# A change to a kernel

A Trainium2 kernel in Tile for eight cores. Each change is traced through the code before it is run; then its result is given, and at the end why.

## The inputs

From the reference program:

~~~python
D_MODEL = 1024
BATCH = 1
SEQ = 512
DEPTH = 1
HEAD_DIM = 64
N_HEADS_FOX = 8
N_HEADS_DIL = 8
D_FOX = N_HEADS_FOX * HEAD_DIM
D_DIL = N_HEADS_DIL * HEAD_DIM
D_MIX = D_FOX + D_DIL
D_PROJ = 3 * D_FOX + 3 * D_DIL + N_HEADS_FOX
DIL_PATTERNS = ((128, 1), (512, 4), (2048, 16))
BLOCK = 128
ROPE_THETA = 10000.0
N_GROUPS = 4
EXPERTS_PER_GROUP = 8
N_EXPERTS = N_GROUPS * EXPERTS_PER_GROUP
TOP_K_INNER = 2
D_EXPERT = 512
EPS = 1e-6
NEG = -1e30
FORGET_BIAS_INIT = 3.0
kernel_name = "hymba_fox_dilated_hmoe_block"
_drawn_inputs = setup_float32
def setup_float32(seed: int = 0) -> dict:
    key = jax.random.key(0)
    ks = jax.random.split(key, 20)
    f32 = jnp.float32
    def nrm(k, shape, scale):
        return jax.random.normal(k, shape, f32) * scale
    def gain(k, shape):
        return 1.0 + 0.02 * jax.random.normal(k, shape, f32)
    return {
        "x": jax.random.normal(ks[0], (BATCH, SEQ, D_MODEL), f32),
        "norm_mix": gain(ks[1], (DEPTH, D_MODEL)),
        "w_in": nrm(ks[2], (DEPTH, D_MODEL, D_PROJ), D_MODEL ** -0.5),
        "b_forget": FORGET_BIAS_INIT + 0.1 * jax.random.normal(ks[3], (DEPTH, N_HEADS_FOX), f32),
        "q_norm_fox": gain(ks[4], (DEPTH, HEAD_DIM)),
        "k_norm_fox": gain(ks[5], (DEPTH, HEAD_DIM)),
        "q_norm_dil": gain(ks[6], (DEPTH, HEAD_DIM)),
        "k_norm_dil": gain(ks[7], (DEPTH, HEAD_DIM)),
        "out_norm_fox": gain(ks[8], (DEPTH, D_FOX)),
        "out_norm_dil": gain(ks[9], (DEPTH, D_DIL)),
        "w_out": nrm(ks[10], (DEPTH, D_MIX, D_MODEL), D_MIX ** -0.5),
        "norm_ffn": gain(ks[11], (DEPTH, D_MODEL)),
        "w_router_group": nrm(ks[12], (DEPTH, D_MODEL, N_GROUPS), D_MODEL ** -0.5),
        "b_router_group": nrm(ks[13], (DEPTH, N_GROUPS), 0.01),
        "w_router_expert": nrm(ks[14], (DEPTH, N_GROUPS, D_MODEL, EXPERTS_PER_GROUP), D_MODEL ** -0.5),
        "b_router_expert": nrm(ks[15], (DEPTH, N_GROUPS, EXPERTS_PER_GROUP), 0.01),
        "w_gate": nrm(ks[16], (DEPTH, N_EXPERTS, D_MODEL, D_EXPERT), D_MODEL ** -0.5),
        "w_up": nrm(ks[17], (DEPTH, N_EXPERTS, D_MODEL, D_EXPERT), D_MODEL ** -0.5),
        "w_down": nrm(ks[18], (DEPTH, N_EXPERTS, D_EXPERT, D_MODEL), D_EXPERT ** -0.5),
    }
def setup_float32(seed=0):
    import zlib
    import numpy as np
    out = dict(_drawn_inputs(seed))
    spreads = {}
    factors = {'q_norm_fox': 10.724,
     'k_norm_fox': 3.373,
     'q_norm_dil': 3.165,
     'k_norm_dil': 3.597,
     'out_norm_dil': 9.021,
     'b_router_group': 29.127,
     'b_router_expert': 25.109,
     'out_norm_fox': 7.506,
     'norm_ffn': 5.72}
    for name, (base, spread) in spreads.items():
        noise = np.random.default_rng([zlib.crc32(name.encode()), seed]).standard_normal(out[name].shape)
        drawn = base * np.exp(spread * noise) if base else spread * noise
        out[name] = __import__('jax').numpy.asarray(drawn.astype(out[name].dtype))
    for name, factor in factors.items():
        out[name] = (out[name] * factor).astype(out[name].dtype)
    return out
def setup_inputs():
    return {k: jnp.asarray(v).astype(jnp.bfloat16) for k, v in setup_float32(0).items()}
~~~

## The kernel

This version passes the check below. Parts that the changes do not touch are left out, as marked.

~~~python
import numpy as np
import ml_dtypes
import concourse.bass as bass
import concourse.tile as tile
from concourse import mybir
F32 = mybir.dt.float32
BF16 = mybir.dt.bfloat16
FP16 = mybir.dt.float16
I32 = mybir.dt.int32
ALU = mybir.AluOpType
ACTF = mybir.ActivationFunctionType
AX = mybir.AxisListType
EPS = 1e-6
CAP = 64
ENG = mybir.EngineType
GROUPS = [list(range(8))]
def input_shard_spec():
    ax = ("core_a", "core_b", "hbm")
    return {
        "w_gate": (None, ax, None, None),
        "w_up": (None, ax, None, None),
        "w_down": (None, ax, None, None),
        "b_forget": (None, ax),
    }
# ... lines 25 to 28 left out
    def block(delta):
        d = delta * 128 + p - c
        m = ((d >= 0) & (d <= 128)).astype(np.float64) + ((d >= 0) & (d % 4 == 0)) + ((d >= 0) & (d % 16 == 0))
        return np.where(m > 0, np.log(np.maximum(m, 1)), neg).astype(np.float32)
    bd = np.concatenate([block(3), block(2), block(1), block(0)], axis=1)
# ... lines 34 to 49 left out
def kernel(tc, ins, outs):
# ... lines 51 to 55 left out
    b16_dram = nc.inline_tensor(b16_np, "tabb")
    def ts(o, i, s1, op0, s2=None, op1=ALU.bypass, eng=None, **kw):
        return (eng or nc.vector).tensor_scalar(out=o, in0=i, scalar1=s1, scalar2=s2, op0=op0, op1=op1, **kw)
    def tt(o, a, b, op, eng=None):
        return (eng or nc.vector).tensor_tensor(out=o, in0=a, in1=b, op=op)
    def stt(o, a, s, b, op0, op1, **kw):
        return nc.vector.scalar_tensor_tensor(out=o, in0=a, scalar=s, in1=b, op0=op0, op1=op1, **kw)
    def act(o, i, f, **kw):
        return nc.scalar.activation(out=o, in_=i, func=f, **kw)
    def zipped(*lists):
        n = max(len(x) for x in lists)
        for i in range(n):
            for x in lists:
                for f in x[i * len(x) // n:(i + 1) * len(x) // n]:
                    f()
    with (
        tc.sbuf_pool(name="const", bufs=1) as cst,
        tc.sbuf_pool(name="wts", bufs=1) as wts,
        tc.sbuf_pool(name="work", bufs=1) as wk,
        tc.psum_pool(name="ps", bufs=2) as pp,
        tc.manual_schedule(engines={ENG.PE, ENG.Activation, ENG.DVE, ENG.Pool, ENG.SP}),
    ):
        def psum(tag, dt=F32, cols=512):
            return pp.tile([128, cols], dt, tag=tag, name="ps_" + tag)
        def rsqrt(dst, src, scale, eps, n, np_=128, tag=""):
            m = wk.tile([128, n], F32, name="rs_m" + tag)[:np_]
            y = wk.tile([128, n], F32, name="rs_y" + tag)[:np_]
            a = wk.tile([128, n], F32, name="rs_a" + tag)[:np_]
            return [
                lambda: ts(m, src, scale, ALU.mult, eps, ALU.add),
                lambda: ts(y.bitcast(I32), m.bitcast(I32), -0.5, ALU.mult, float(0x5F1FFFF9), ALU.add),
                lambda: tt(a, y, y, ALU.mult),
                lambda: stt(a, a, -0.703952253, m, ALU.mult, ALU.mult),
                lambda: stt(y, a, 0.703952253 * 2.38924456, y, ALU.add, ALU.mult),
                lambda: tt(a, y, y, ALU.mult),
                lambda: stt(a, a, -0.5, m, ALU.mult, ALU.mult),
                lambda: stt(dst, a, 1.5, y, ALU.add, ALU.mult),
            ]
        pid_v = nc.vector.partition_id()
        early = tc.sbuf_pool(name="early", bufs=1)
        ep = early.__enter__()
        x_sb = ep.tile([128, 4, 1024], BF16, name="x_sb")
        xv = ins["x"][0]
        for t in range(4):
            (nc.sync if t > 1 else nc.scalar).dma_start(out=x_sb[:, t, :], in_=xv[t * 128:(t + 1) * 128, :])
        pid_s = nc.sync.partition_id()
        warm = cst.tile([128, 1], F32, name="warm")
        nc.vector.memset(warm[:], 0.0)
        lf = wk.tile([128, 8], F32, name="lf")
        nc.vector.memset(lf[:, 4:5], 0.0)
        nc.scalar.preload_act_table_set("natural_log_exp_and_others")
        w_sb = ep.tile([128, 8, 385], BF16, name="w_sb")
        wv = ins["w_in"][0]
        for g in range(2):
            src = wv[:, g * 1536:(g + 1) * 1536].rearrange("(p k) (j h c) -> p k j h c", p=128, j=3, h=8)
            dst = w_sb[:, :, 0:384].rearrange("p k (j g c) -> p k j g c", j=3, g=2)
            for j in range(3):
                nc.sync.dma_start(out=dst[:, :, j, g, :], in_=src[:, :, j, bass.ds(pid_s, 1), :].rearrange("p k h c -> p k (h c)"))
        nc.sync.dma_start(out=w_sb[:, :, 384:385], in_=wv[:, 3072:3080].rearrange("(p k) h -> p k h", p=128)[:, :, bass.ds(pid_s, 1)])
        tabb = cst.tile([128, b16_np.shape[1]], BF16, name="tabb_sb")
        nc.gpsimd.dma_start(out=tabb[:], in_=b16_dram[:, :])
        gmix = cst.tile([128, 8], BF16, name="gmix")
        nc.gpsimd.dma_start(out=gmix[:], in_=ins["norm_mix"][0].rearrange("(p k) -> p k", p=128))
        gqk = cst.tile([128, 4, 64], BF16, name="gqk")
        for i, n in enumerate(["q_norm_fox", "q_norm_dil", "k_norm_fox", "k_norm_dil"]):
            nc.gpsimd.dma_start(out=gqk[:, i, :], in_=ins[n][0].partition_broadcast(128))
        bfor = cst.tile([128, 1], BF16, name="bfor")
        nc.gpsimd.dma_start(out=bfor[:], in_=ins["b_forget"][0].partition_broadcast(128))
        rope_t = cst.tile([128, 512], F32, name="rope_t")
        nc.sync.dma_start(out=rope_t[:], in_=rope_dram[:, :])
        tabf = cst.tile([128, f32_np.shape[1]], F32, name="tabf_sb")
        nc.sync.dma_start(out=tabf[:], in_=f32_dram[:, :])
        wo = []
        for i, (r0, nr) in enumerate([(0, 2), (2, 2), (4, 1), (5, 1), (6, 1), (7, 1)]):
            w_ = wts.tile([128, nr, 1024], BF16, name=f"wo{i}")
            for g in range(2):
                lo = g * 512 + r0 * 64
                nc.sync.dma_start(out=w_[g * 64:(g + 1) * 64], in_=ins["w_out"][0][lo:lo + nr * 64, :].rearrange("(r p) d -> p r d", p=64))
            wo += [w_[:, r] for r in range(nr)]
        xr = cst.tile([128, 512], BF16, name="xr")
        xt = xv.rearrange("(t s p) d -> s t p d", t=4, s=8)
        for hf in range(2):
            for t in range(4):
                nc.sync.dma_start(
                    out=xr[hf * 64 + t * 16:hf * 64 + (t + 1) * 16, :],
                    in_=xt[bass.ds(pid_s, 1), t, :, hf * 512:(hf + 1) * 512].rearrange("s p d -> (s p) d"),
                )
        ones_f = cst.tile([128, 128], F32, name="ones_f")
        nc.gpsimd.memset(ones_f[:], 1.0)
        ident_h = cst.tile([128, 128], FP16, name="ident_h")
        nc.gpsimd.tensor_copy(ident_h[:], tabb[:, 0:128])
        gqk_f = cst.tile([128, 4, 64], F32, name="gqk_f")
        ts(gqk_f[:, 0:2, :], gqk[:, 0:2, :], 0.125, ALU.mult, eng=nc.gpsimd)
        nc.gpsimd.tensor_copy(gqk_f[:, 2:4, :], gqk[:, 2:4, :])
        bfor_f = cst.tile([128, 1], F32, name="bfor_f")
        nc.gpsimd.tensor_copy(bfor_f[:], bfor[:])
        rg = ep.tile([128, 4, 2, 2, 64], F32, name="rg")
        ropev = rope_t[:].rearrange("p (t s c) -> p t s c", t=4, s=2)
        gd = gqk_f[:].rearrange("p (a b) c -> p a b c", b=2)[:, :, 1, :]
        tt(gqk_f[:, 0, :], gqk_f[:, 0, :], gqk_f[:, 2, :], ALU.mult, nc.gpsimd)
        for ts_ in (slice(0, 1), slice(1, 4)):
            n = ts_.stop - ts_.start
            tt(rg[:, ts_, 0], ropev[:, ts_, 0, :].unsqueeze(2).to_broadcast([128, n, 2, 64]), gd.unsqueeze(1).to_broadcast([128, n, 2, 64]), ALU.mult, nc.gpsimd)
            for hf in range(2):
                o, s_ = slice(hf * 32, hf * 32 + 32), slice(32 - hf * 32, 64 - hf * 32)
                tt(rg[:, ts_, 1, :, o], ropev[:, ts_, 1, o].unsqueeze(2).to_broadcast([128, n, 2, 32]), gd[:, :, s_].unsqueeze(1).to_broadcast([128, n, 2, 32]), ALU.mult, nc.gpsimd)
        gout = cst.tile([128, 8], BF16, name="gout")
        nc.gpsimd.dma_start(out=gout[0:64, :], in_=ins["out_norm_fox"][0].rearrange("(r p) -> p r", p=64))
        nc.gpsimd.dma_start(out=gout[64:128, :], in_=ins["out_norm_dil"][0].rearrange("(r p) -> p r", p=64))
        gffn = cst.tile([128, 512], BF16, name="gffn")
        for hf in range(2):
            nc.gpsimd.dma_start(out=gffn[hf * 64:(hf + 1) * 64, :], in_=ins["norm_ffn"][0][hf * 512:(hf + 1) * 512].partition_broadcast(64))
        gfr = cst.tile([128, 8], BF16, name="gfr")
        nc.gpsimd.dma_start(out=gfr[:].rearrange("p (q b) -> p q b", q=4), in_=ins["norm_ffn"][0].rearrange("(q p b) -> p q b", q=4, p=128))
        wr = cst.tile([128, 5, 4, 16], BF16, name="wr")
        nc.gpsimd.dma_start(out=wr[:, 4, :, 0:8], in_=ins["w_router_group"][0].rearrange("(q p b) g -> p q (b g)", q=4, p=128))
        for g in range(4):
            nc.gpsimd.dma_start(out=wr[:, g], in_=ins["w_router_expert"][0][g].rearrange("(q p b) e -> p q (b e)", q=4, p=128))
        br = cst.tile([64, 36], BF16, name="br")
        nc.gpsimd.dma_start(out=br[:, 0:4], in_=ins["b_router_group"][0].partition_broadcast(64))
        nc.gpsimd.dma_start(out=br[:, 4:36], in_=ins["b_router_expert"][0].rearrange("g e -> (g e)").partition_broadcast(64))
        wg, wu, wd = [], [], []
        LOADS = []
        for e in range(4):
            g_ = wts.tile([128, 8, 512], BF16, name=f"wg{e}")
            u_ = wts.tile([128, 8, 512], BF16, name=f"wu{e}")
            d_ = wts.tile([128, 4, 1024], BF16, name=f"wd{e}")
            LOADS.append((g_, ins["w_gate"][0][e]))
            LOADS.append((u_, ins["w_up"][0][e]))
            LOADS.append((d_, ins["w_down"][0][e]))
            wg.append(g_)
            wu.append(u_)
            wd.append(d_)
        def load_weights(lo, hi, hold=False):
            for i in range(lo, hi):
                w_, src = LOADS[i]
                if hold and i == lo:
                    nc.vector.memset(w_[0:1, 0, 0:1], 0.0)
                nc.sync.dma_start(out=w_[:], in_=src.rearrange("(k p) f -> p k f", p=128))
        load_weights(0, 5)
        ident = tabf[:, 0:128]
        pair_f = tabf[:, 128:256]
        tri_f = tabf[:, 256:384]
        bias_d = tabf[:, 384:896]
        ident_b = tabb[:, 0:128]
        tri_b = tabb[:, 128:256]
        ones_b = tabb[:, 256:384]
        iota_b = tabb[:, 384:384 + CAP]
        cmask_b = tabb[:, 384 + CAP:512 + CAP]
        own_b = tabb[:, 512 + CAP:768 + CAP].rearrange("p (t c) -> p t c", t=4)
        gout_f = cst.tile([128, 8], F32, name="gout_f")
        nc.gpsimd.tensor_copy(gout_f[:], gout[:])
        gfr_f = cst.tile([128, 8], F32, name="gfr_f")
        nc.gpsimd.tensor_copy(gfr_f[:], gfr[:])
        wr_f = cst.tile([128, 8, 36], F32, name="wr_f")
        wrv = wr_f[:].rearrange("p (q b) z -> p q b z", q=4)
        gfv = gfr_f[:].rearrange("p (q b) -> p q b", q=4).unsqueeze(3)
        tt(wrv[:, :, :, 0:4], wr[:, 4, :, 0:8].rearrange("p q (b g) -> p q b g", b=2), gfv.to_broadcast([128, 4, 2, 4]), ALU.mult, nc.gpsimd)
        for g in range(4):
            tt(wrv[:, :, :, 4 + g * 8:12 + g * 8], wr[:, g].rearrange("p q (b e) -> p q b e", b=2), gfv.to_broadcast([128, 4, 2, 8]), ALU.mult, nc.gpsimd)
        br_f = cst.tile([64, 36], F32, name="br_f")
        nc.gpsimd.tensor_copy(br_f[:], br[:])
        ssx = wk.tile([128, 4], F32, name="ssx")
        junk = wk.tile([128, 1024], BF16, name="junk")
        junk2 = wk.tile([128, 1024], BF16, name="junk2")
        gmix_f = cst.tile([128, 8], F32, name="gmix_f")
        def ssx_dve(t):
            nc.vector.tensor_tensor_reduce(out=junk2[:], in0=x_sb[:, t, :], in1=x_sb[:, t, :], scale=1.0, scalar=0.0, op0=ALU.mult, op1=ALU.add, accum_out=ssx[:, t:t + 1])
        ssx_dve(0)
        nc.vector.tensor_copy(gmix_f[:], gmix[:])
        ssx_dve(2)
        ssx_dve(3)
        act(junk[:], x_sb[:, 1, :], ACTF.Square, accum_out=ssx[:, 1:2])
        rx = wk.tile([128, 4], F32, name="rx")
        epsx = wk.tile([128, 4], F32, name="epsx")
        xh = ep.tile([128, 8, 512], BF16, name="xh")
        xl = ep.tile([128, 8, 512], BF16, name="xl")
        xs = x_sb[:].rearrange("p t (c k) -> p t k c", k=8)
        XT = []
        for k2 in range(4):
            pt = psum("ac"[k2 % 2], BF16, 1024)
            XT.append(pt)
        for t in (0, 2, 1, 3):
# ... lines 239 to 245 left out
        vv = wk.tile([128, 4, 2, 64], F32, name="vv")
        fz = wk.tile([128, 4], F32, name="fz")
        F = ep.tile([128, 4, 4, 64], F32, name="F")
        H = ep.tile([128, 4, 640], FP16, name="H")
        T = ep.tile([128, 4, 5, 128], FP16, name="T")
        ssq = wk.tile([128, 4, 4], F32, name="ssq")
        rqk = wk.tile([128, 4, 4], F32, name="rqk")
        o_sb = wk.tile([128, 4, 130], F32, name="o_sb")
        ncum = ep.tile([128, 512], F32, name="ncum")
        PS, QN, AT = {}, {}, {}
        def project(t):
            ps = PS[t] = psum("bd"[t % 2])
            for k in (0, 2, 4, 6, 1, 3, 5, 7):
                nc.tensor.matmul(ps[:, 0:385], lhsT=xh[:, k, t * 128:(t + 1) * 128], rhs=w_sb[:, k, :], start=(k == 0), stop=False)
            for k in (0, 2, 4, 6, 1, 3, 5, 7):
                nc.tensor.matmul(ps[:, 0:385], lhsT=xl[:, k, t * 128:(t + 1) * 128], rhs=w_sb[:, k, :], start=False, stop=(k == 7))
        def squares(t):
            QN[t] = ep.tile([128, 4, 64], F32, name=f"qn{t}", tag="qn", bufs=2)
            act(QN[t][:].rearrange("p j c -> p (j c)"), PS[t][:, 0:256], ACTF.Square)
        def evac(t):
            act(fz[:, t:t + 1], PS[t][:, 384:385], ACTF.Copy, scale=rx[:, t:t + 1])
            act(vv[:, t], PS[t][:, 256:384], ACTF.Copy, scale=rx[:, t:t + 1])
        def chain(t):
            return [
                lambda: nc.vector.tensor_reduce(out=ssq[:, t, :], in_=QN[t][:], axis=AX.X, op=ALU.add),
            ] + rsqrt(rqk[:, t, :], ssq[:, t, :], 1.0 / 64, epsx[:, t:t + 1], 4, tag=f"q{t}")
        def views(t):
            f = F[:, t]
            fd = f.rearrange("p (a b) c -> p a b c", b=2)[:, :, 1, :]
            h_ = H[:, t]
            qhi = h_[:, 0:384].rearrange("p (a b) -> p a b", b=192)[:, :, 0:64]
            khi = h_[:, 256:512].rearrange("p (a d c) -> p a d c", a=2, d=2)
            return f, fd, h_, qhi, khi
        def pre(t):
            f, fd, h_, qhi, khi = views(t)
            pd = PS[t][:, 0:256].rearrange("p (a b c) -> p a b c", a=2, b=2)[:, :, 1, :]
            t1 = ep.tile([128, 2, 64], F32, name=f"t1{t}", tag="t1", bufs=2)
            t2 = ep.tile([128, 2, 64], F32, name=f"t2{t}", tag="t2", bufs=2)
            def rot(hf):
                o = slice(hf * 32, hf * 32 + 32)
                s = slice(32 - hf * 32, 64 - hf * 32)
                tt(t2[:, :, o], pd[:, :, s], rg[:, t, 1, :, o], ALU.mult)
# ... lines 288 to 294 left out
        def raw_k(t):
            nc.scalar.copy(F[:, t, 2, :], PS[t][:, 128:192])
        def post(t):
            f, fd, h_, qhi, khi = views(t)
            return [
                lambda: tt(f, f, rqk[:, t, :].unsqueeze(2).to_broadcast([128, 4, 64]), ALU.mult),
                lambda: (k_hi(t), nc.vector.tensor_copy(qhi, f[:, 0:2, :])),
                lambda: tt(h_[:, 64:192].rearrange("p (a c) -> p a c", a=2), f[:, 0:2, :], qhi, ALU.subtract),
                lambda: tt(h_[:, 512:640].rearrange("p (a c) -> p a c", a=2), f[:, 2:4, :], khi[:, :, 0, :], ALU.subtract),
            ]
        def k_hi(t):
            f, fd, h_, qhi, khi = views(t)
            nc.scalar.copy(khi, f[:, 2:4, :].unsqueeze(2).to_broadcast([128, 2, 2, 64]))
        def flip(t, copy):
            pt = psum("a", FP16, 1024)
            for j in range(5):
                nc.tensor.transpose(pt[:, j * 128:(j + 1) * 128], H[:, t, j * 128:(j + 1) * 128], ident_h[:])
            copy(T[:, t].rearrange("p j c -> p (j c)"), pt[:, 0:640])
        def score(t, g):
            n = (t + 1) * 128
            ps = psum("b")
            psv = ps[:, 0:n].rearrange("p (t c) -> p t c", c=128)
            rows = slice(g * 64, g * 64 + 64)
            nc.tensor.matmul(psv, lhsT=T[:, t, g, :], rhs=T[:, 0:t + 1, 2 + g, :], start=True, stop=False)
            nc.tensor.matmul(psv, lhsT=T[rows, t, g, :], rhs=T[rows, 0:t + 1, 4, :], start=False, stop=(g == 1))
            if g == 0:
                nc.tensor.matmul(ps[:, n - 128:n], lhsT=ident_b, rhs=cmask_b, start=False, stop=True)
            AT[t, g] = [ps]
        def lowest(t, g):
            n = (t + 1) * 128
            ps = AT[t, g][0]
            bias = bias_d[:, 512 - n:512] if g else ncum[:, 0:n]
            s = ep.tile([128, 512], F32, name=f"s{g}{t}", tag="s", bufs=3)
            mn = wk.tile([128, 1], F32, name=f"mn{g}{t}")
            nc.vector.tensor_tensor_reduce(out=s[:, 0:n], in0=ps[:, 0:n], in1=bias, scale=-1.0, scalar=3e38, op0=ALU.add, op1=ALU.min, accum_out=mn[:])
            AT[t, g] += [s, mn]
        def expo(t, g):
            n = (t + 1) * 128
            _, s, mn = AT[t, g]
            l = wk.tile([128, 1], F32, name=f"l{g}{t}")
            act(s[:, 0:n], s[:, 0:n], ACTF.Exp, scale=-1.0, bias=mn[:], accum_out=l[:])
            AT[t, g] += [l]
        def flip_p(t, g, copy):
            n = (t + 1) * 128
            s = AT[t, g][1]
            pt = psum("c")
            for k in range(t + 1):
                nc.tensor.transpose(pt[:, k * 128:(k + 1) * 128], s[:, k * 128:(k + 1) * 128], ident)
            pT = ep.tile([128, 512], F32, name=f"pT{g}{t}", tag="pT", bufs=2)
            copy(pT[:, 0:n], pt[:, 0:n])
            AT[t, g] += [pT]
        def pv(t, g):
            pT = AT[t, g][4]
            po = psum("d")
            for k in range(t + 1):
                nc.tensor.matmul(po[:, 0:64], lhsT=pT[:, k * 128:(k + 1) * 128], rhs=vv[:, k, g, :], start=(k == 0), stop=(k == t))
            AT[t, g] += [po]
        def out_o(t, g):
            l, po = AT[t, g][3], AT[t, g][5]
            o_ = o_sb[:, t, g * 64:(g + 1) * 64]
            rl = wk.tile([128, 1], F32, name=f"rl{g}{t}")
            nc.vector.reciprocal(rl[:], l[:])
            ts(o_, po[:, 0:64], rl[:], ALU.mult)
            nc.vector.tensor_tensor_reduce(out=junk2[:, 0:64], in0=o_, in1=o_, scale=1.0, scalar=0.0, op0=ALU.mult, op1=ALU.add, accum_out=o_sb[:, t, 128 + g:129 + g])
        def stir(n, tag="a"):
            pj = psum(tag)
            for i in range(n):
                nc.tensor.matmul(pj[:], lhsT=ident_b, rhs=tabb[:, 0:512], start=True, stop=True)
        z = wk.tile([128, 4], F32, name="z")
        az = wk.tile([128, 4], F32, name="az")
        def gate_in():
            ts(z[:], fz[:], bfor_f[:], ALU.add)
            stt(az[:], z[:], -1.0, z[:], ALU.mult, ALU.max)
        def gate_log():
            act(az[:], az[:], ACTF.Exp, scale=-1.0)
            act(az[:], az[:], ACTF.Ln, bias=1.0)
        def gate_out():
            def add(t):
                tt(lf[:, 5 + t:6 + t], lf[:, 4 + t:5 + t], lf[:, t:t + 1], ALU.add)
            return [lambda: stt(lf[:, 0:4], z[:], 0.0, az[:], ALU.min, ALU.subtract), lambda: add(0), lambda: add(1), lambda: add(2)]
        def cumulate():
            pc = psum("a")
            for t in range(4):
                c_ = pc[:, t * 128:(t + 1) * 128]
                nc.tensor.matmul(c_, lhsT=lf[:, t:t + 1].to_broadcast([128, 128]), rhs=tri_f, start=True, stop=(t == 0))
                if t:
                    nc.tensor.matmul(c_, lhsT=lf[:, 4 + t:5 + t].to_broadcast([128, 128]), rhs=ones_f[:], start=False, stop=True)
            return lambda: act(ncum[:], pc[:], ACTF.Copy, scale=-1.0)
        V, S = nc.vector.tensor_copy, nc.scalar.copy
        def run(*lists):
            zipped(*lists)
        def wait(n):
            return [lambda: None] * n
        def run(*lists):
            zipped(*lists)
        def wait(n):
            return [lambda: None] * n
# ... lines 392 to 444 left out
        for i in range(len(seq) + 1):
# ... lines 446 to 452 left out
            if i + 2 < len(seq):
                expo(*seq[i + 2])
            stir(1)
            if i:
                out_o(*seq[i - 1])
        early.__exit__(None, None, None)
        late = tc.sbuf_pool(name="late", bufs=1, reuse_waits="tile")
        lp = late.__enter__()
        ob = lp.tile([64, 8, 130], F32, name="ob")
        with tc.collective(replica_groups=GROUPS, shared_outs=[ob[:]], sems=1, stream="o") as cc:
            (recv,) = cc.sems
            inc = cc.remote_dma_broadcast_einops(
                ob[:], o_sb[:], remote_sem=recv, rearrange="R (S p) t f -> S (t p) R f", sizes={"S": 8, "p": 16})
            cc.wait_inc(recv, inc, acquire=[ob[:]])
        pw = [psum("b"), psum("d")]
        for c in range(2):
            for hf in range(2):
                nc.tensor.matmul(pw[c][hf * 64:(hf + 1) * 64, 0:256], lhsT=ident_b[:, hf * 64:(hf + 1) * 64], rhs=xr[:, c * 256:(c + 1) * 256], start=True, stop=False, skip_group_check=True)
        stir(14)
        sso = wk.tile([64, 2], F32, name="sso")
        nc.vector.tensor_reduce(out=sso[:], in_=ob[:, :, 128:130].rearrange("p r g -> p g r"), axis=AX.X, op=ALU.add)
        load_weights(5, 8, hold=True)
        rso = wk.tile([64, 2], F32, name="rso")
        for f in rsqrt(rso[:], sso[:], 1.0 / 512, EPS, 2, 64, tag="o"):
            f()
        oT = lp.tile([128, 8, 64], F32, name="oT")
        o_hi = lp.tile([128, 8, 64], FP16, name="o_hi")
        o_lo = lp.tile([128, 8, 64], FP16, name="o_lo")
        for q in range(2):
            r_ = slice(q * 4, q * 4 + 4)
            ts(ob[:, r_, 0:64], ob[:, r_, 0:64], rso[:, 0:1], ALU.mult)
            act(ob[:, r_, 64:128], ob[:, r_, 64:128], ACTF.Copy, scale=rso[:, 1:2])
        PO = []
        for q in range(2):
            pt = psum("a")
            PO.append(pt)
            for r in range(4):
                nc.tensor.transpose(pt[:, r * 64:(r + 1) * 64], ob[:, q * 4 + r, 0:128], ident[0:64, 0:64])
        for q in range(2):
            r_ = slice(q * 4, q * 4 + 4)
            tt(oT[:, r_], PO[q][:, 0:256].rearrange("p (r c) -> p r c", r=4), gout_f[:, r_].unsqueeze(2).to_broadcast([128, 4, 64]), ALU.mult)
            S(o_hi[:, r_], oT[:, r_])
            tt(o_lo[:, r_], oT[:, r_], o_hi[:, r_], ALU.subtract)
        h = wk.tile([128, 512], F32, name="h")
        ssh = wk.tile([128, 2], F32, name="ssh")
        mine = lp.tile([128, 512], BF16, name="mine")
        hT = wk.tile([128, 4, 128], F32, name="hTr")
        for c in range(2):
            for r0 in (0, 4):
                for src in (o_hi, o_lo):
                    for r in range(r0, r0 + 4):
                        for hf in range(2):
                            nc.tensor.matmul(pw[c][hf * 64:(hf + 1) * 64, 0:256], lhsT=src[:, r, :], rhs=wo[r][:, hf * 512 + c * 256:hf * 512 + (c + 1) * 256], start=False, stop=(r == 7 and src is o_lo), skip_group_check=True)
        pm = psum("a")
        PT = []
        for c in range(2):
            cs = slice(c * 256, (c + 1) * 256)
            S(h[:, cs], pw[c][:, 0:256])
            nc.vector.tensor_tensor_reduce(out=junk2[:, 0:256], in0=h[:, cs], in1=h[:, cs], scale=1.0, scalar=0.0, op0=ALU.mult, op1=ALU.add, accum_out=ssh[:, c:c + 1])
            tt(mine[:, cs], h[:, cs], gffn[:, cs], ALU.mult)
            pt = psum("c")
            hv = h[:, cs].rearrange("p (c b) -> p b c", b=2)
            for b in range(2):
                nc.tensor.transpose(pt[:, b * 128:(b + 1) * 128], hv[:, b, :], ident)
            PT.append(pt)
        for c in range(2):
            nc.tensor.matmul(pm[:, 0:1], lhsT=pair_f, rhs=ssh[:, c:c + 1], start=(c == 0), stop=(c == 1))
            S(hT[:, 2 * c:2 * c + 2].rearrange("p b c -> p (b c)"), PT[c][:, 0:256])
        pz = psum("d")
        for i in range(8):
            c, b, hf = i // 4, i // 2 % 2, i % 2
            nc.tensor.matmul(pz[0:64, 0:36], lhsT=hT[:, 2 * c + b, hf * 64:(hf + 1) * 64], rhs=wr_f[:, hf * 4 + c * 2 + b, :], start=(i == 0), stop=(i == 7))
        rh = wk.tile([128, 1], F32, name="rh")
        for f in rsqrt(rh[:], pm[:, 0:1], 1.0, EPS, 1, tag="h"):
            f()
        zr = wk.tile([64, 36], F32, name="zr")
        stt(zr[:], pz[0:64, 0:36], rh[0:64], br_f[:], ALU.mult, ALU.add)
        al = lp.tile([128, 8, 512], BF16, name="al")
        gall = lp.tile([128, 4, 33], F32, name="gall")
        comb = lp.tile([64, 33], F32, name="comb")
        nc.scalar.copy(comb[:, 32:33], rh[0:64])
        with tc.collective(replica_groups=GROUPS, shared_outs=[al[:], gall[:]], sems=2, stream="h") as cc:
            recv_h, recv_g = cc.sems
            inc_h = cc.remote_dma_broadcast_einops(
                al[:], mine[:], remote_sem=recv_h, repeat="R (q p) f -> S (R p) q f", sizes={"q": 8, "p": 16})
            mg = wk.tile([64, 1], F32, name="mg")
            nc.vector.tensor_reduce(out=mg[:], in_=zr[:, 0:4], axis=AX.X, op=ALU.max, negate=True)
            eg = wk.tile([64, 4], F32, name="eg")
            sg = wk.tile([64, 1], F32, name="sg")
            act(eg[:], zr[:, 0:4], ACTF.Exp, bias=mg[:], accum_out=sg[:])
            ng = wk.tile([64, 4], F32, name="ng")
            ts(ng[:], zr[:, 0:4], mg[:], ALU.add, 0.0, ALU.is_lt)
            zm = wk.tile([64, 4, 8], F32, name="zm")
            stt(zm[:], ng[:].unsqueeze(2).to_broadcast([64, 4, 8]), -1e30, zr[:, 4:36].rearrange("p (g e) -> p g e", g=4), ALU.mult, ALU.add)
            zmf = zm[:].rearrange("p g e -> p (g e)")
            top = wk.tile([64, 8], F32, name="top")
            nc.vector.max(top[:], zmf)
            dv = wk.tile([64, 1], F32, name="dv")
            tt(dv[:], top[:, 1:2], top[:, 0:1], ALU.subtract)
            e2 = wk.tile([64, 1], F32, name="e2")
            act(e2[:], dv[:], ACTF.Exp)
            act(warm[0:64], e2[:], ACTF.Silu)
            den = wk.tile([64, 1], F32, name="den")
            c1 = wk.tile([64, 32], F32, name="c1")
            ts(c1[:], zmf, top[:, 0:1], ALU.is_equal)
            c2 = wk.tile([64, 32], F32, name="c2")
            ts(c2[:], zmf, top[:, 1:2], ALU.is_equal)
            stt(den[:], e2[:], 1.0, sg[:], ALU.add, ALU.mult)
            g1 = wk.tile([64, 1], F32, name="g1")
            nc.vector.reciprocal(g1[:], den[:])
            stt(c1[:], c2[:], e2[:], c1[:], ALU.mult, ALU.add)
            ts(comb[:, 0:32], c1[:], g1[:], ALU.mult)
            inc_g = cc.remote_dma_broadcast_einops(
                gall[:], comb[:], remote_sem=recv_g, repeat="R (t p) f -> S (R p) t f", sizes={"t": 4, "p": 16})
            cc.wait_inc(recv_g, inc_g, acquire=[gall[:]])
            cc.wait_inc(recv_h, inc_h, acquire=[al[:]])
        stir(13)
        ga = wk.tile([128, 4, 4], F32, name="ga")
        nc.vector.tensor_copy(ga[:], gall[:, :, bass.ds(pid_v * 4, 4)])
        load_weights(8, 12, hold=True)
        m4 = wk.tile([128, 4, 4], BF16, name="m4")
        ts(m4[:], ga[:], 0.0, ALU.is_gt)
        pc = psum("a")
        m4f = m4[:].rearrange("p t e -> p (t e)")
        nc.tensor.matmul(pc[:, 0:16], lhsT=tri_b, rhs=m4f, start=True, stop=False, skip_group_check=True)
        for t in range(4):
            nc.tensor.matmul(pc[:, 4 * t + 4:20].rearrange("p (t e) -> p t e", e=4), lhsT=ones_b, rhs=m4[:, t, :].unsqueeze(1).to_broadcast([128, 4 - t, 4]), start=False, stop=(t == 3), skip_group_check=True)
        pos = wk.tile([128, 16], F32, name="pos")
        stt(pos[:], pc[:, 0:16], 1.0, m4f, ALU.add, ALU.mult)
        most = wk.tile([128, 1], F32, name="most")
        most_i = wk.tile([128, 1], I32, name="most_i")
        sel = lp.tile([128, 4, 4, CAP], BF16, name="sel")
        selg = lp.tile([128, 4, 4, CAP], BF16, name="selg")
        selr = lp.tile([128, 4, 4, CAP], BF16, name="selr")
        xg = lp.tile([128, 8, 4 * CAP], BF16, name="xg")
        def dispatch(extra=lambda: None):
            for t in range(4):
                tt(sel[:, t], iota_b.unsqueeze(1).to_broadcast([128, 4, CAP]), pos[:, t * 4:(t + 1) * 4].unsqueeze(2).to_broadcast([128, 4, CAP]), ALU.is_equal)
                act(selr[:, t].rearrange("p e c -> p (e c)"), sel[:, t].rearrange("p e c -> p (e c)"), ACTF.Copy, scale=gall[:, t, 32:33])
            extra()
            PG = [psum(t_) for t_ in "bdbd"]
            for t in range(4):
                for d in range(8):
                    ps = PG[d // 2]
                    nc.tensor.matmul(ps[:, d % 2 * 256:(d % 2 + 1) * 256], lhsT=al[:, d // 4 * 4 + t, d % 4 * 128:(d % 4 + 1) * 128], rhs=selr[:, t].rearrange("p e c -> p (e c)"), start=(t == 0 and d % 2 == 0), stop=(t == 3), skip_group_check=True)
            for d2 in range(4):
                (V if d2 % 2 else S)(xg[:, d2 * 2:d2 * 2 + 2, :], PG[d2][:].rearrange("p (d c) -> p d c", d=2))
            for t in range(4):
                tt(selg[:, t], sel[:, t], ga[:, t, :].unsqueeze(2).to_broadcast([128, 4, CAP]), ALU.mult)
        def count():
            nc.vector.tensor_reduce(out=most[:], in_=pc[:, 16:20], axis=AX.X, op=ALU.max)
            nc.vector.tensor_copy(most_i[:], most[:])
        y_sb = lp.tile([128, 2, 1024], BF16, name="y_sb", tag="ob")
        hx = lp.tile([128, 4, 4, CAP], BF16, name="hx")
        selT = lp.tile([128, 2, 512], BF16, name="selT")
        def gate_up(e):
            pgu = psum("a")
            pgv = pgu[:].rearrange("p (u f c) -> p u f c", u=2, f=4)
            for u, w_ in enumerate((wg[e], wu[e])):
                for f in range(4):
                    for k in range(8):
                        nc.tensor.matmul(pgv[:, u, f, :], lhsT=w_[:, k, f * 128:(f + 1) * 128], rhs=xg[:, k, e * CAP:(e + 1) * CAP], start=(k == 0), stop=(k == 7))
            sl = lp.tile([128, 256], F32, name=f"sl{e}", tag="sl", bufs=2)
            act(sl[:], pgu[:, 0:256], ACTF.Silu)
            tt(hx[:, e].rearrange("p f c -> p (f c)"), sl[:], pgu[:, 256:512], ALU.mult)
        def down(pr, j):
            py = psum("cd"[j])
            pyv = py[:].rearrange("p (h f) -> p h f", h=2)
            for f in range(4):
                for ei in range(2):
                    e = pr * 2 + ei
                    wdv = wd[e][:, f, :].rearrange("p (h j c) -> p h j c", h=2, j=2)[:, :, j, :]
                    nc.tensor.matmul(pyv[ei * 64:(ei + 1) * 64], lhsT=hx[:, e, f, :], rhs=wdv, start=(f == 0), stop=(f == 3))
            if j:
                V(y_sb[:, pr, 512:768], py[:, 0:256])
# ... lines 628 to 630 left out
        def turn():
            pt = psum("c", BF16, 1024)
            for pr in range(2):
                for t in range(4):
                    nc.tensor.transpose(pt[:, pr * 512 + t * 128:pr * 512 + (t + 1) * 128], selg[:, t, 2 * pr:2 * pr + 2, :].rearrange("p e c -> p (e c)"), ident_b)
            V(selT[:].rearrange("p r c -> p (r c)"), pt[:])
        yt0 = wts.tile([128, 8, 256], BF16, name="yt0", tag="wo0")
        yt1 = [wts.tile([128, 4, 256], BF16, name=f"yt1{hf}", tag=f"wo{2 + hf}") for hf in range(2)]
        def put(o, i, add, eng):
            if add:
                tt(o, i, o, ALU.add)
            else:
                eng(o, i)
        def scatter0(add=False):
            ytv = yt0[:].rearrange("p (h t) f -> p h t f", h=2)
            for t in range(4):
                ps = psum("ab"[t % 2])
                for pr in range(2):
                    nc.tensor.matmul(ps[:], lhsT=selT[:, pr, t * 128:(t + 1) * 128], rhs=y_sb[:, pr, 0:512], start=(pr == 0), stop=(pr == 1))
                put(ytv[:, :, t, :], ps[:].rearrange("p (h f) -> p h f", h=2), add, V if t % 2 else S)
        def scatter1(hf, add=False):
            ps = [psum("a"), psum("b")]
            for pr in range(2):
                for t in range(4):
                    nc.tensor.matmul(ps[t // 2][:, t % 2 * 256:(t % 2 + 1) * 256], lhsT=selT[:, pr, t * 128:(t + 1) * 128], rhs=y_sb[:, pr, 512 + hf * 256:768 + hf * 256], start=(pr == 0 and t % 2 == 0), stop=(pr == 1), skip_group_check=True)
            for t2 in range(2):
                put(yt1[hf][:, 2 * t2:2 * t2 + 2, :].rearrange("p t f -> p (t f)"), ps[t2][:], add, V if t2 else S)
# ... lines 658 to 667 left out
        yr0 = lp.tile([128, 8, 256], BF16, name="yr0")
        yr1 = [lp.tile([128, 4, 256], BF16, name=f"yr1{hf}") for hf in range(2)]
        fa0 = wts.tile([128, 8, 256], BF16, name="fa0", tag="wo1")
        fa1 = [wts.tile([128, 4, 256], BF16, name=f"fa1{hf}", tag=f"wo{4 + hf}") for hf in range(2)]
        fin0 = wk.tile([128, 256], BF16, name="fin0")
        fin1 = [wk.tile([128, 256], BF16, name=f"fin1{hf}") for hf in range(2)]
        H64 = [slice(0, 64), slice(64, 128)]
        def combine0():
            pf = psum("c")
            for r in range(8):
                nc.tensor.matmul(pf[:, 0:256], lhsT=ident_b, rhs=yr0[:, r, :], start=(r == 0), stop=(r == 7))
            tt(fin0[:], pf[:, 0:256], h[:, 0:256], ALU.add)
        def combine1(hf):
            pf = psum("d")
            for t in range(4):
                nc.tensor.matmul(pf[H64[hf], 0:256], lhsT=own_b[:, t, :], rhs=yr1[hf][:, t, :], start=(t == 0), stop=(t == 3))
            tt(fin1[hf][H64[hf]], pf[H64[hf], 0:256], h[H64[hf], 256:512], ALU.add)
        with tc.collective(replica_groups=GROUPS, shared_outs=[yr0[:], yr1[0][:], yr1[1][:], fa0[:], fa1[0][:], fa1[1][:]], sems=6, stream="y") as cc:
            SY, SF = cc.sems[0:3], cc.sems[3:6]
            def send_y0():
                return cc.remote_dma_broadcast_einops(yr0[:], yt0[:], remote_sem=SY[0], rearrange="R (S p) q f -> S (q p) R f", sizes={"S": 8, "p": 16})
            def send_y1(hf):
                return cc.remote_dma_broadcast_einops(yr1[hf][:], yt1[hf][:], remote_sem=SY[1 + hf], rearrange="R (S p) t f -> S (R p) t f", sizes={"S": 8, "p": 16})
            def send_f0():
                return cc.remote_dma_broadcast_einops(fa0[:], fin0[:], remote_sem=SF[0], repeat="R (q p) f -> S (R p) q f", sizes={"q": 8, "p": 16})
            def send_f1(hf):
                return cc.remote_dma_broadcast_einops(fa1[hf][:], fin1[hf][H64[hf]], remote_sem=SF[1 + hf], repeat="R (t p) f -> S (R p) t f", sizes={"t": 4, "p": 16})
# ... lines 695 to 736 left out
        for hf in range(2):
            (nc.sync if hf else nc.scalar).dma_start(out=ov[:, hf, :, 0, :], in_=fa0[:, hf * 4:hf * 4 + 4, :])
        for hf in range(2):
# ... lines 740 to 742 left out
~~~

## The check

Each version is built for the chip and then run in the instruction-level simulator with its race detector on. The run must end, and the outputs must be finite and agree with the reference within bounds. A version can fail by a data race, a semaphore race, a deadlock, NaN or inf, wrong values, a read of memory that it has not written, or a refusal by the build. The simulator fills memory that was never written with NaN and refuses most reads of bytes that still belong to an earlier tile. Tile gives a tile its slot at its first write; tiles of one tag take their slots in the order in which the code first writes them, while other ready work may be reordered; a deadlock over slots is found when the kernel is built.

## Change 1, to the kernel above

~~~diff
--- before.py
+++ after.py
@@ -91,6 +91,16 @@
                 lambda: stt(a, a, -0.5, m, ALU.mult, ALU.mult),
                 lambda: stt(dst, a, 1.5, y, ALU.add, ALU.mult),
             ]
+        def rsqrt1(dst, src, scale, eps, tag):
+            m, m1, m2, y, a = (wk.tile([128, 1], F32, name=f"r1_{n}{tag}")[:] for n in ("m", "m1", "m2", "y", "a"))
+            ts(m, src, scale, ALU.mult, eps, ALU.add)
+            ts(y.bitcast(I32), m.bitcast(I32), -0.5, ALU.mult, float(0x5F1FFFF9), ALU.add)
+            ts(m1, m, -0.703952253, ALU.mult)
+            stt(a, y, y, m1, ALU.mult, ALU.mult)
+            ts(m2, m, -0.5, ALU.mult)
+            stt(y, a, 0.703952253 * 2.38924456, y, ALU.add, ALU.mult)
+            stt(a, y, y, m2, ALU.mult, ALU.mult)
+            stt(dst, a, 1.5, y, ALU.add, ALU.mult)
         pid_v = nc.vector.partition_id()
         early = tc.sbuf_pool(name="early", bufs=1)
         ep = early.__enter__()
@@ -132,6 +142,9 @@
                 lo = g * 512 + r0 * 64
                 nc.sync.dma_start(out=w_[g * 64:(g + 1) * 64], in_=ins["w_out"][0][lo:lo + nr * 64, :].rearrange("(r p) d -> p r d", p=64))
             wo += [w_[:, r] for r in range(nr)]
+        gout = cst.tile([128, 2, 64], BF16, name="gout")
+        for g, n in enumerate(["out_norm_fox", "out_norm_dil"]):
+            nc.sync.dma_start(out=gout[:, g, :], in_=ins[n][0][bass.ds(pid_s * 64, 64)].partition_broadcast(128))
         xr = cst.tile([128, 512], BF16, name="xr")
         xt = xv.rearrange("(t s p) d -> s t p d", t=4, s=8)
         for hf in range(2):
@@ -159,9 +172,6 @@
             for hf in range(2):
                 o, s_ = slice(hf * 32, hf * 32 + 32), slice(32 - hf * 32, 64 - hf * 32)
                 tt(rg[:, ts_, 1, :, o], ropev[:, ts_, 1, o].unsqueeze(2).to_broadcast([128, n, 2, 32]), gd[:, :, s_].unsqueeze(1).to_broadcast([128, n, 2, 32]), ALU.mult, nc.gpsimd)
-        gout = cst.tile([128, 8], BF16, name="gout")
-        nc.gpsimd.dma_start(out=gout[0:64, :], in_=ins["out_norm_fox"][0].rearrange("(r p) -> p r", p=64))
-        nc.gpsimd.dma_start(out=gout[64:128, :], in_=ins["out_norm_dil"][0].rearrange("(r p) -> p r", p=64))
         gffn = cst.tile([128, 512], BF16, name="gffn")
         for hf in range(2):
             nc.gpsimd.dma_start(out=gffn[hf * 64:(hf + 1) * 64, :], in_=ins["norm_ffn"][0][hf * 512:(hf + 1) * 512].partition_broadcast(64))
@@ -192,7 +202,7 @@
                 if hold and i == lo:
                     nc.vector.memset(w_[0:1, 0, 0:1], 0.0)
                 nc.sync.dma_start(out=w_[:], in_=src.rearrange("(k p) f -> p k f", p=128))
-        load_weights(0, 5)
+        load_weights(0, 7)
         ident = tabf[:, 0:128]
         pair_f = tabf[:, 128:256]
         tri_f = tabf[:, 256:384]
@@ -203,8 +213,6 @@
         iota_b = tabb[:, 384:384 + CAP]
         cmask_b = tabb[:, 384 + CAP:512 + CAP]
         own_b = tabb[:, 512 + CAP:768 + CAP].rearrange("p (t c) -> p t c", t=4)
-        gout_f = cst.tile([128, 8], F32, name="gout_f")
-        nc.gpsimd.tensor_copy(gout_f[:], gout[:])
         gfr_f = cst.tile([128, 8], F32, name="gfr_f")
         nc.gpsimd.tensor_copy(gfr_f[:], gfr[:])
         wr_f = cst.tile([128, 8, 36], F32, name="wr_f")
@@ -354,8 +362,8 @@
             o_ = o_sb[:, t, g * 64:(g + 1) * 64]
             rl = wk.tile([128, 1], F32, name=f"rl{g}{t}")
             nc.vector.reciprocal(rl[:], l[:])
-            ts(o_, po[:, 0:64], rl[:], ALU.mult)
-            nc.vector.tensor_tensor_reduce(out=junk2[:, 0:64], in0=o_, in1=o_, scale=1.0, scalar=0.0, op0=ALU.mult, op1=ALU.add, accum_out=o_sb[:, t, 128 + g:129 + g])
+            stt(o_, po[:, 0:64], rl[:], gout[:, g, :], ALU.mult, ALU.mult)
+            act(junk[:, 0:64], po[:, 0:64], ACTF.Square, scale=rl[:], accum_out=o_sb[:, t, 128 + g:129 + g])
         def stir(n, tag="a"):
             pj = psum(tag)
             for i in range(n):
@@ -465,34 +473,28 @@
                 ob[:], o_sb[:], remote_sem=recv, rearrange="R (S p) t f -> S (t p) R f", sizes={"S": 8, "p": 16})
             cc.wait_inc(recv, inc, acquire=[ob[:]])
         pw = [psum("b"), psum("d")]
-        for c in range(2):
-            for hf in range(2):
-                nc.tensor.matmul(pw[c][hf * 64:(hf + 1) * 64, 0:256], lhsT=ident_b[:, hf * 64:(hf + 1) * 64], rhs=xr[:, c * 256:(c + 1) * 256], start=True, stop=False, skip_group_check=True)
-        stir(14)
+        stir(7)
         sso = wk.tile([64, 2], F32, name="sso")
         nc.vector.tensor_reduce(out=sso[:], in_=ob[:, :, 128:130].rearrange("p r g -> p g r"), axis=AX.X, op=ALU.add)
-        load_weights(5, 8, hold=True)
-        rso = wk.tile([64, 2], F32, name="rso")
-        for f in rsqrt(rso[:], sso[:], 1.0 / 512, EPS, 2, 64, tag="o"):
-            f()
-        oT = lp.tile([128, 8, 64], F32, name="oT")
-        o_hi = lp.tile([128, 8, 64], FP16, name="o_hi")
-        o_lo = lp.tile([128, 8, 64], FP16, name="o_lo")
-        for q in range(2):
-            r_ = slice(q * 4, q * 4 + 4)
-            ts(ob[:, r_, 0:64], ob[:, r_, 0:64], rso[:, 0:1], ALU.mult)
-            act(ob[:, r_, 64:128], ob[:, r_, 64:128], ACTF.Copy, scale=rso[:, 1:2])
+        load_weights(7, 10, hold=True)
+        o_hi = lp.tile([128, 8, 64], BF16, name="o_hi")
+        o_lo = lp.tile([128, 8, 64], BF16, name="o_lo")
         PO = []
         for q in range(2):
             pt = psum("a")
             PO.append(pt)
             for r in range(4):
                 nc.tensor.transpose(pt[:, r * 64:(r + 1) * 64], ob[:, q * 4 + r, 0:128], ident[0:64, 0:64])
+        pn = psum("c")
+        nc.tensor.matmul(pn[:, 0:2], lhsT=pair_f[0:64, :], rhs=sso[:], start=True, stop=True)
         for q in range(2):
             r_ = slice(q * 4, q * 4 + 4)
-            tt(oT[:, r_], PO[q][:, 0:256].rearrange("p (r c) -> p r c", r=4), gout_f[:, r_].unsqueeze(2).to_broadcast([128, 4, 64]), ALU.mult)
-            S(o_hi[:, r_], oT[:, r_])
-            tt(o_lo[:, r_], oT[:, r_], o_hi[:, r_], ALU.subtract)
+            pv_ = PO[q][:, 0:256].rearrange("p (r c) -> p r c", r=4)
+            S(o_hi[:, r_], pv_)
+            tt(o_lo[:, r_], pv_, o_hi[:, r_], ALU.subtract)
+        rso = wk.tile([128, 2], F32, name="rso")
+        for f in rsqrt(rso[:], pn[:, 0:2], 2.0, EPS, 2, tag="o"):
+            f()
         h = wk.tile([128, 512], F32, name="h")
         ssh = wk.tile([128, 2], F32, name="ssh")
         mine = lp.tile([128, 512], BF16, name="mine")
@@ -501,14 +503,17 @@
             for r0 in (0, 4):
                 for src in (o_hi, o_lo):
                     for r in range(r0, r0 + 4):
-                        for hf in range(2):
-                            nc.tensor.matmul(pw[c][hf * 64:(hf + 1) * 64, 0:256], lhsT=src[:, r, :], rhs=wo[r][:, hf * 512 + c * 256:hf * 512 + (c + 1) * 256], start=False, stop=(r == 7 and src is o_lo), skip_group_check=True)
+                        for g in range(2):
+                            for hf in range(2):
+                                gs = slice(g * 64, g * 64 + 64)
+                                nc.tensor.matmul(pw[c][hf * 64:(hf + 1) * 64, g * 256:(g + 1) * 256], lhsT=src[gs, r, :], rhs=wo[r][gs, hf * 512 + c * 256:hf * 512 + (c + 1) * 256], start=(r == 0 and src is o_hi and g == 0), stop=(r == 7 and src is o_lo), skip_group_check=True)
         pm = psum("a")
         PT = []
         for c in range(2):
             cs = slice(c * 256, (c + 1) * 256)
-            S(h[:, cs], pw[c][:, 0:256])
-            nc.vector.tensor_tensor_reduce(out=junk2[:, 0:256], in0=h[:, cs], in1=h[:, cs], scale=1.0, scalar=0.0, op0=ALU.mult, op1=ALU.add, accum_out=ssh[:, c:c + 1])
+            stt(h[:, cs], pw[c][:, 0:256], rso[:, 0:1], xr[:, cs], ALU.mult, ALU.add)
+            stt(h[:, cs], pw[c][:, 256:512], rso[:, 1:2], h[:, cs], ALU.mult, ALU.add)
+            act(junk[:, 0:256], h[:, cs], ACTF.Square, accum_out=ssh[:, c:c + 1])
             tt(mine[:, cs], h[:, cs], gffn[:, cs], ALU.mult)
             pt = psum("c")
             hv = h[:, cs].rearrange("p (c b) -> p b c", b=2)
@@ -523,13 +528,12 @@
             c, b, hf = i // 4, i // 2 % 2, i % 2
             nc.tensor.matmul(pz[0:64, 0:36], lhsT=hT[:, 2 * c + b, hf * 64:(hf + 1) * 64], rhs=wr_f[:, hf * 4 + c * 2 + b, :], start=(i == 0), stop=(i == 7))
         rh = wk.tile([128, 1], F32, name="rh")
-        for f in rsqrt(rh[:], pm[:, 0:1], 1.0, EPS, 1, tag="h"):
-            f()
+        rsqrt1(rh[:], pm[:, 0:1], 1.0, EPS, "h")
         zr = wk.tile([64, 36], F32, name="zr")
         stt(zr[:], pz[0:64, 0:36], rh[0:64], br_f[:], ALU.mult, ALU.add)
         al = lp.tile([128, 8, 512], BF16, name="al")
-        gall = lp.tile([128, 4, 33], F32, name="gall")
-        comb = lp.tile([64, 33], F32, name="comb")
+        gall = lp.tile([128, 4, 34], F32, name="gall")
+        comb = lp.tile([64, 34], F32, name="comb")
         nc.scalar.copy(comb[:, 32:33], rh[0:64])
         with tc.collective(replica_groups=GROUPS, shared_outs=[al[:], gall[:]], sems=2, stream="h") as cc:
             recv_h, recv_g = cc.sems
@@ -552,33 +556,29 @@
             e2 = wk.tile([64, 1], F32, name="e2")
             act(e2[:], dv[:], ACTF.Exp)
             act(warm[0:64], e2[:], ACTF.Silu)
-            den = wk.tile([64, 1], F32, name="den")
             c1 = wk.tile([64, 32], F32, name="c1")
             ts(c1[:], zmf, top[:, 0:1], ALU.is_equal)
             c2 = wk.tile([64, 32], F32, name="c2")
             ts(c2[:], zmf, top[:, 1:2], ALU.is_equal)
-            stt(den[:], e2[:], 1.0, sg[:], ALU.add, ALU.mult)
-            g1 = wk.tile([64, 1], F32, name="g1")
-            nc.vector.reciprocal(g1[:], den[:])
-            stt(c1[:], c2[:], e2[:], c1[:], ALU.mult, ALU.add)
-            ts(comb[:, 0:32], c1[:], g1[:], ALU.mult)
+            stt(comb[:, 0:32], c2[:], e2[:], c1[:], ALU.mult, ALU.add)
+            stt(comb[:, 33:34], e2[:], 1.0, sg[:], ALU.add, ALU.mult)
             inc_g = cc.remote_dma_broadcast_einops(
                 gall[:], comb[:], remote_sem=recv_g, repeat="R (t p) f -> S (R p) t f", sizes={"t": 4, "p": 16})
             cc.wait_inc(recv_g, inc_g, acquire=[gall[:]])
             cc.wait_inc(recv_h, inc_h, acquire=[al[:]])
-        stir(13)
+        stir(18)
         ga = wk.tile([128, 4, 4], F32, name="ga")
-        nc.vector.tensor_copy(ga[:], gall[:, :, bass.ds(pid_v * 4, 4)])
-        load_weights(8, 12, hold=True)
         m4 = wk.tile([128, 4, 4], BF16, name="m4")
-        ts(m4[:], ga[:], 0.0, ALU.is_gt)
+        ts(m4[:], gall[:, :, bass.ds(pid_v * 4, 4)], 0.0, ALU.is_gt)
         pc = psum("a")
         m4f = m4[:].rearrange("p t e -> p (t e)")
         nc.tensor.matmul(pc[:, 0:16], lhsT=tri_b, rhs=m4f, start=True, stop=False, skip_group_check=True)
         for t in range(4):
             nc.tensor.matmul(pc[:, 4 * t + 4:20].rearrange("p (t e) -> p t e", e=4), lhsT=ones_b, rhs=m4[:, t, :].unsqueeze(1).to_broadcast([128, 4 - t, 4]), start=False, stop=(t == 3), skip_group_check=True)
+        load_weights(10, 12, hold=True)
         pos = wk.tile([128, 16], F32, name="pos")
         stt(pos[:], pc[:, 0:16], 1.0, m4f, ALU.add, ALU.mult)
+        rden = wk.tile([128, 4], F32, name="rden")
         most = wk.tile([128, 1], F32, name="most")
         most_i = wk.tile([128, 1], I32, name="most_i")
         sel = lp.tile([128, 4, 4, CAP], BF16, name="sel")
@@ -602,6 +602,8 @@
         def count():
             nc.vector.tensor_reduce(out=most[:], in_=pc[:, 16:20], axis=AX.X, op=ALU.max)
             nc.vector.tensor_copy(most_i[:], most[:])
+            nc.vector.reciprocal(rden[:], gall[:, :, 33])
+            tt(ga[:], gall[:, :, bass.ds(pid_v * 4, 4)], rden[:].unsqueeze(2).to_broadcast([128, 4, 4]), ALU.mult)
         y_sb = lp.tile([128, 2, 1024], BF16, name="y_sb", tag="ob")
         hx = lp.tile([128, 4, 4, CAP], BF16, name="hx")
         selT = lp.tile([128, 2, 512], BF16, name="selT")
~~~

### Trace

1. Hunks in order.
 - `rsqrt1`: new helper, five [128,1] F32 tiles in `wk`.
 - `gout`: now [128,2,64] BF16, loaded on the SP queue at `pid_s * 64`; the old loads and `gout_f` are gone.
 - `load_weights(0, 7)`, later (7,10) and (10,12).
 - `out_o`: `stt` with `gout`, then an ACT Square with `accum_out`.
 - Residual matmuls into `pw` removed; `stir(7)`.
 - `rso` comes from `pn`, PSUM tag "c"; `oT` and the scaling of `ob` removed; `o_hi`, `o_lo` are BF16.
 - `pw` matmuls split by `g` into rows 0-63 and 64-127, columns 0:256 and 256:512.
 - `h` built by two `stt`; Square on ACT.
 - `rsqrt1` for `rh`.
 - `gall`, `comb` are 34 wide, column 33 carrying the denominator.
 - `m4` reads `gall`; `ga` and `rden` are computed in `count`.

2. `rsqrt1`. `m1 = -0.7039*m`, then `a = y*y*m1`; `m2 = -0.5*m`, then `a = y*y*m2`. The old list computed `(y*y)*const*m`. The algebra is the same. `pm` is the only PSUM input, in the first `ts`; each later operand is written a few DVE lines above its read, and Tile supplies the waits. Closed.

3. `gout`. Is the slice the right head? Core s sends its own head as block R=s of `ob`; the old table indexed r as the head and p within 64, so `[pid_s*64, +64)` is head s. BF16 to BF16 on SP has no cast. `stt(o_, po[:, 0:64], rl[:], gout[:, g, :], ...)` has one PSUM tensor and one SBUF tensor, which the PSUM rule permits. It gives o·gain, while the Square reads `po` with scale `rl`, hence the sum of the ungained o², as before. DVE and ACT both read po's bank; Tile serialises a same-bank pair of two engines. `rl` is written by DVE before both. The collective reads `o_sb` after both writers. Closed.

4. Weights. `LOADS` has 12 entries: 0..6, 7..9, 10..11 covers each once. Entry 7 is `wu2` and entry 10 is `wu3`; each hold memset writes one element, and the DMA over it follows by tile dependency. All are separate `wts` tiles. Space: `gout` takes 256 B while 2 KiB of `oT` is removed; growth is small.

5. Normalisation. Is 2.0 the right scale? `pm` uses `pair_f` with scale 1.0 for a mean over 1024, so `pair_f` must hold 1/1024 where p and column agree mod 64 (`_tables` is partly left out; this is inferred from the passing use). `pair_f[0:64]` times `sso` [64,2] gives, on row m, sum of token m%64 over 1024; times 2.0 this is the sum over 512. `rso` [128,2] then matches `h` rows hf*64+token. Since each group's gain is already applied, rso multiplies each group's projection after the matmul, which is linear. Columns 0:256 hold g=0 and 256:512 hold g=1, and `stt` reads them with `rso[:, 0:1]` and `rso[:, 1:2]`. The residual is `xr[:, cs]`, as the identity matmul delivered it. Values agree.

6. Tag "c": `pn`, then two `PT` tiles with two slots. The second `PT` takes pn's slot, whose only reader is the first `ts` of `rsqrt`, placed earlier on DVE. No cycle. Tag "a": `stir`, `PO[0]`, `PO[1]`, `pm`; each reader comes before the next need. Closed.

7. BF16 hi/lo: hi leaves about 2^-9 relative, and lo rounds that again, about 2^-17 in total. Less than the FP16 pair, but small against BF16 weights and outputs. Not a likely failure by itself.

8. `pw` written bits. For c=0: (r=0,o_hi,g=0,hf=0) has start, clearing the 2 KiB bank on quadrants 0 and 1; (g=0,hf=1) clears quadrants 2 and 3. Then (g=1,hf=0) and (g=1,hf=1) run without start on columns 256:512, whose bits are clear, so they overwrite. At r=1 all accumulate; the last trip is r=7 with o_lo, stop. Executed strictly one after another, the sums are right.

9. Are they executed one after another? `lhsT=src[gs, r, :]` and `rhs=wo[r][gs, ...]` start at partition 0 for g=0 and 64 for g=1, with K=64; the output starts at partition 0 or 64, with M=64. The tile positions for the first four matmuls are (0,0), (0,64), (64,0), (64,64): four disjoint 64x64 parts of the array. The Trainium skill's tensor-engine page says matmuls on different tiles overlap, starting about 4 ns apart, and each streams N=256 columns, over 100 ns even warm. So (64,0) starts while (0,0) is still writing.

10. Where do they write? (0,0) writes bank `pw[0]`, partitions 0-63, columns 0:256. (64,0) writes bank `pw[0]`, partitions 0-63, columns 256:512. [128,512] F32 is one 2 KiB bank. Same bank, same quadrants, different row tiles. The Trainium skill's PSUM page says different row tiles may not access one bank at the same time, and two such TensorE writes into one bank × quadrant raise the collision error; disjoint columns do not help, because the guard is by bank × quadrant.

11. Does some line order them? Both are on TensorE, so Tile leaves them queue order only, which is not enough across row tiles. There is no semaphore wait between them, and the intervening (0,64) matmul is concurrent too. The pattern repeats for all 8 r, both sources and both c. The old code had K=128 here, with only column tiles differing, which may share a bank. In `score`, one bank receives full-height matmuls and one half-height row tile, so no two row tiles of one mode meet there. The suspicion stands.

12. `h` stage. `stt(h, pw, rso1, h)` is in place over the same elements; ACT squares h afterwards into `junk`, with `ssh` as accumulator. `mine` and the transposes read h after the second `stt`. Closed.

13. Router. `comb` columns 0:32, 32 and 33 are all written before the send. The weight is (c2·e2+c1)/den, formed as `gall*rden`; `m4` tests a positive numerator, the same set as before. `ga` is now first written in `count`, and `dispatch` reads it for `selg` after `extra()`; the calls lie in omitted lines, so the order is not shown and no fault is claimed.

14. Weighing: the arithmetic, slots and operands all hold. The one fault found is steps 9-11, two row tiles writing one PSUM bank and the same quadrants unordered, on the first trip of the loop. The forecast is a reported PSUM bank conflict; the remaining doubt is whether the checker models concurrent row tiles.

Verdict before the run: it fails with a data race (chance of passing: 24 in 100).

### Result

The version failed with a data race.

~~~text
concourse.bass_interp.WorkerRaceCondition: Worker process crashed during simulation: 1 (exit code 1), 2 (exit code 1), 3 (exit code 1), 4 (exit code 1), 6 (exit code 1), 7 (exit code 1), 8 (exit code 1)
Worker 1 raised bass_rust.PsumBankConflict: PSUM bank conflict (core 0): PE WRITE(ps_b_770) and the earlier PE WRITE(ps_b_770) both use PSUM bank 6, partitions 0-31, and nothing orders them: the earlier instruction is PE instruction #388 and engine PE is only synchronized with PE instructions through #381. PSUM collision: two Tensor Engine matmuls from different row tiles (stationary operands at SBUF partitions 0 and 64, tiling mode 64x64) write the same PSUM bank quadrant (partitions 0-63 and 0-63) without ordering. The PE array runs different row tiles of one tiling mode concurrently; on trn [cut]
Prior Instruction I-820 :  PE Matmult wait:S[DMAHW5_88]>=32 out=[dt.float32@ps_b_770_set:[[512, 64], [1, 256]]] in=[dt.bfloat16@wo0_148_set:[[2048, 64], [1, 256]], dt.bfloat16@o_hi_786_set:[[512, 64], [1, 64]]] start_tensor_calc=True stop_tensor_calc=False tile_size=(64, 64) tile_position=(0, 0) ldweights=False  layer=timed_kernel
Current Instruction I-822 :  PE Matmult wait:S[DMAHW6_88]>=32 out=[dt.float32@ps_b_770_set+256:[[512, 64], [1, 256]]] in=[dt.bfloat16@wo0_148_set+131072:[[2048, 64], [1, 256]], dt.bfloat16@o_hi_786_set+32768:[[512, 64], [1, 64]]] start_tensor_calc=False stop_tensor_calc=False tile_size=(64, 64) tile_position=(64, 0) ldweights=False  layer=timed_kernel
Prior Instruction Traceback:
File "kernel.py", line 509, in kernel
nc.tensor.matmul(pw[c][hf * 64:(hf + 1) * 64, g * 256:(g + 1) * 256], lhsT=src[gs, r, :], rhs=wo[r][gs, hf * 512 + c * 256:hf * 512 + (c + 1) * 256], start=(r == 0 and src is o_hi and g == 0), stop=(r == 7 and src is o_lo), skip_group_check=True)
~~~

## Trying a fix

Steps 9 to 11 found it: I-820, tile_position (0, 0), and I-822, (64, 0), write `ps_b_770`, which is `pw[0]`, in bank 6 at columns 0 and 256. PE is synchronized only through #381, before #388. Each `g` needs its own bank; the message's explanation is cut.

~~~diff
--- before.py
+++ after.py
@@ -473,5 +473,5 @@
                 ob[:], o_sb[:], remote_sem=recv, rearrange="R (S p) t f -> S (t p) R f", sizes={"S": 8, "p": 16})
             cc.wait_inc(recv, inc, acquire=[ob[:]])
-        pw = [psum("b"), psum("d")]
+        pw = [[psum("b"), psum("d")] for c in range(2)]
         stir(7)
         sso = wk.tile([64, 2], F32, name="sso")
@@ -507,11 +507,11 @@
                             for hf in range(2):
                                 gs = slice(g * 64, g * 64 + 64)
-                                nc.tensor.matmul(pw[c][hf * 64:(hf + 1) * 64, g * 256:(g + 1) * 256], lhsT=src[gs, r, :], rhs=wo[r][gs, hf * 512 + c * 256:hf * 512 + (c + 1) * 256], start=(r == 0 and src is o_hi and g == 0), stop=(r == 7 and src is o_lo), skip_group_check=True)
+                                nc.tensor.matmul(pw[c][g][hf * 64:(hf + 1) * 64, 0:256], lhsT=src[gs, r, :], rhs=wo[r][gs, hf * 512 + c * 256:hf * 512 + (c + 1) * 256], start=(r == 0 and src is o_hi), stop=(r == 7 and src is o_lo), skip_group_check=True)
         pm = psum("a")
         PT = []
         for c in range(2):
             cs = slice(c * 256, (c + 1) * 256)
-            stt(h[:, cs], pw[c][:, 0:256], rso[:, 0:1], xr[:, cs], ALU.mult, ALU.add)
-            stt(h[:, cs], pw[c][:, 256:512], rso[:, 1:2], h[:, cs], ALU.mult, ALU.add)
+            stt(h[:, cs], pw[c][0][:, 0:256], rso[:, 0:1], xr[:, cs], ALU.mult, ALU.add)
+            stt(h[:, cs], pw[c][1][:, 0:256], rso[:, 1:2], h[:, cs], ALU.mult, ALU.add)
             act(junk[:, 0:256], h[:, cs], ACTF.Square, accum_out=ssh[:, c:c + 1])
             tt(mine[:, cs], h[:, cs], gffn[:, cs], ALU.mult)
~~~

Each bank now receives one row tile, and its two column tiles write different quadrants. Each `g` starts its own group, so no written bit is inherited. Four `pw` tiles fill both slots of tags "b" and "d"; `pz` takes a "d" slot after the `stt` that reads it, so no cycle arises. The PSUM total stays at eight banks. What remains is a fault hidden later, such as the place where `count` writes `ga`, or the BF16 pair's accuracy at the router. Chance of passing: 85 in 100.

The patched version passed the check.

The passing run confirms that giving each `g` its own bank removes the conflict and that no second fault stopped the check; it was not run on a chip. The patch cures the fault and adds no wait between the two row tiles. A wait that ordered them would have removed the conflict too, so a bank for each `g` is one cure and not, as the try says, a need. It gives up only the packing of both groups into one bank, holding two more slots of tags "b" and "d" until `h` is built. The change's other hunks passed together with it, none tested alone.

## Why change 1 failed

The deciding rule, from the Trainium skill's PSUM page, is that software must keep TensorE writes from different row tiles of one mode out of the same bank and quadrant at the same time; disjoint columns do not separate them. Before the change K=128 protected these lines, since the halves differed in column tile only.

A run on a chip would be wrong too: the page measured error 1004 at four or more fp32 columns per matmul, and these have 256.

The trace in hindsight. The forecast was right, and steps 9 to 11 decided it. Step 10's bank arithmetic holds: 512 F32 columns are 2 KiB.

Step 11's "no semaphore wait between them" is loose: I-822 prints a wait on `S[DMAHW6_88]`, but that is a DMA semaphore and does not order it after I-820.

Step 5 rested on an inferred value of `pair_f`, from left-out lines; step 13 left the call order of `count` and `dispatch` open. The patched version keeps both and passes the check, which bears them out for the simulator. The failing run settles step 14's doubt whether the checker models concurrent row tiles: it does.

To carry over. When a matmul is split along the contraction into operands starting at partitions 0 and 64, check that no two different row tiles write one PSUM bank and quadrant with nothing ordering them. Separate banks or a wait on the earlier matmul's completion will do; disjoint columns of one bank and TensorE queue order will not.
